# A change to a kernel

A Trainium2 kernel in Tile for eight cores. Each change is traced through the code before it is run; then its result is given, and at the end why.

## The inputs

From the reference program:

~~~python
D_MODEL = 1024
BATCH = 1
SEQ = 128
DEPTH = 1
DEC_BATCH = 1
DEC_SEQ = 512
PAST_LEN = 128
GRID_W = 64
N_FOURIER_GROUPS = 4
FOURIER_GROUP_W = 128
D_FOURIER = N_FOURIER_GROUPS * FOURIER_GROUP_W
N_HEADS = 4
DK_HEAD = 128
DV_HEAD = 256
DK_TOT = N_HEADS * DK_HEAD
DV_TOT = N_HEADS * DV_HEAD
GATE_RANK = 16
GATE_TEMP = 16.0
CHUNK = 32
D_FF = 2816
N_MOD = 9
RMS_EPS = 1e-6
POS_BASE = 10000.0
IN_COLS = D_FOURIER + 2 * DK_TOT + 2 * DV_TOT + 2 * GATE_RANK + 2 * D_MODEL
kernel_name = "hybrid_fnet_gla_macaron_dit_step"
_drawn_inputs = setup_float32
def setup_float32(seed: int = 0) -> dict:
    key = jax.random.key(0)
    ks = jax.random.split(key, 32)
    L, D = DEPTH, D_MODEL
    def nrm(k, shape, scale):
        return jax.random.normal(k, shape, jnp.float32) * scale
    def gain(k, shape):
        return 1.0 + 0.02 * jax.random.normal(k, shape, jnp.float32)
    st_shape = (DEC_BATCH, L, N_HEADS, DK_HEAD, DV_HEAD)
    return {
        "x_prompt": nrm(ks[0], (BATCH, SEQ, D), 1.0),
        "x_sample": nrm(ks[1], (DEC_BATCH, DEC_SEQ, D), 1.0),
        "state_gla_fwd": nrm(ks[2], st_shape, 1.0),
        "state_gla_bwd": nrm(ks[3], st_shape, 1.0),
        "c": nrm(ks[4], (DEC_BATCH, D), 1.0),
        "c_ctx": nrm(ks[5], (D,), 1.0),
        "w_ada": nrm(ks[6], (L, D, N_MOD * D), D ** -0.5),
        "b_ada": nrm(ks[7], (L, N_MOD * D), 0.02),
        "norm_ffn1": gain(ks[8], (L, D)),
        "w_ffn1_gate": nrm(ks[9], (L, D, D_FF), D ** -0.5),
        "w_ffn1_up": nrm(ks[10], (L, D, D_FF), D ** -0.5),
        "w_ffn1_down": nrm(ks[11], (L, D_FF, D), D_FF ** -0.5),
        "norm_mix": gain(ks[12], (L, D)),
        "w_in": nrm(ks[13], (L, D, IN_COLS), D ** -0.5),
        "w_alpha_fwd": nrm(ks[14], (L, GATE_RANK, DK_TOT), GATE_RANK ** -0.5),
        "b_alpha_fwd": nrm(ks[15], (L, DK_TOT), 0.1),
        "w_alpha_bwd": nrm(ks[16], (L, GATE_RANK, DK_TOT), GATE_RANK ** -0.5),
        "b_alpha_bwd": nrm(ks[17], (L, DK_TOT), 0.1),
        "gla_norm": gain(ks[18], (L, DV_TOT)),
        "w_proj_fourier": nrm(ks[19], (L, D_FOURIER, D), D_FOURIER ** -0.5),
        "w_proj_gla": nrm(ks[20], (L, DV_TOT, D), DV_TOT ** -0.5),
        "w_out": nrm(ks[21], (L, D, D), D ** -0.5),
        "norm_ffn2": gain(ks[22], (L, D)),
        "w_ffn2_gate": nrm(ks[23], (L, D, D_FF), D ** -0.5),
        "w_ffn2_up": nrm(ks[24], (L, D, D_FF), D ** -0.5),
        "w_ffn2_down": nrm(ks[25], (L, D_FF, D), D_FF ** -0.5),
        "final_norm": gain(ks[26], (D,)),
    }
def setup_float32(seed=0):
    import zlib
    import numpy as np
    out = dict(_drawn_inputs(seed))
    spreads = {}
    factors = {'state_gla_fwd': 58.955,
     'state_gla_bwd': 49.054,
     'norm_ffn1': 6.811,
     'norm_mix': 3.625,
     'gla_norm': 34.552,
     'norm_ffn2': 20.63,
     'final_norm': 7.837,
     'b_alpha_bwd': 2.691}
    for name, (base, spread) in spreads.items():
        noise = np.random.default_rng([zlib.crc32(name.encode()), seed]).standard_normal(out[name].shape)
        drawn = base * np.exp(spread * noise) if base else spread * noise
        out[name] = __import__('jax').numpy.asarray(drawn.astype(out[name].dtype))
    for name, factor in factors.items():
        out[name] = (out[name] * factor).astype(out[name].dtype)
    return out
def setup_inputs():
    return {k: jnp.asarray(v).astype(jnp.bfloat16) for k, v in setup_float32(0).items()}
~~~

## The kernel

This version passes the check below.

~~~python
import numpy as np
import ml_dtypes
from concourse import mybir
import concourse.bass as bass
ALL8 = ("core_a", "core_b", "hbm")
BF = mybir.dt.bfloat16
F32 = mybir.dt.float32
A = mybir.AluOpType
AF = mybir.ActivationFunctionType
RG = [list(range(8))]
D = 1024
NT = 640
EPS = 1e-6
S1 = (0, 256)
S2 = (256, 256)
PR = (512, 128)
def input_shard_spec():
    return {
        "c": (None, ALL8),
        "c_ctx": (ALL8,),
        "w_ada": (None, ALL8, None),
        "x_prompt": (None, None, ALL8),
        "x_sample": (None, None, ALL8),
        "norm_ffn1": (None, ALL8),
        "norm_mix": (None, ALL8),
        "norm_ffn2": (None, ALL8),
        "final_norm": (ALL8,),
        "gla_norm": (None, ALL8),
        "w_ffn1_gate": (None, None, ALL8),
        "w_ffn1_up": (None, None, ALL8),
        "w_ffn1_down": (None, ALL8, None),
        "w_ffn2_gate": (None, None, ALL8),
        "w_ffn2_up": (None, None, ALL8),
        "w_ffn2_down": (None, ALL8, None),
        "w_proj_fourier": (None, None, ALL8),
        "w_proj_gla": (None, None, ALL8),
        "w_out": (None, ALL8, None),
    }
def _consts():
    bf = ml_dtypes.bfloat16
    c = {}
    t = np.arange(512)
    n_freq = D // 4
    omega = (10000.0 ** (-np.arange(n_freq, dtype=np.float64) / n_freq))
    ra = (t // 64)[:, None] * omega
    ca = (t % 64)[:, None] * omega
    pos = np.concatenate([np.sin(ra), np.cos(ra), np.sin(ca), np.cos(ca)], axis=-1)
    c["pos"] = np.ascontiguousarray(pos.T.reshape(8, 128, 512)).astype(np.float32)
    c["ident"] = np.eye(128).astype(bf)
    w = np.arange(128)
    dw = np.zeros((2, 128, 128))
    for half in range(2):
        wo = half * 64 + np.arange(64)
        ang = 2 * np.pi * np.outer(w, wo) / 128
        dw[half, :, 0:64] = np.cos(ang)
        dw[half, :, 64:128] = -np.sin(ang)
    c["dftw"] = dw.astype(bf)
    ang = 2 * np.pi * (np.outer(t, t) % 512) / 512
    ds = np.stack([np.cos(ang), np.sin(ang)]) / 256.0
    c["dfts"] = np.ascontiguousarray(ds.reshape(2, 4, 128, 512).transpose(2, 0, 1, 3)).astype(bf)
    ang = 2 * np.pi * (np.outer(w, w) % 128) / 128
    dp = np.stack([np.cos(ang), np.sin(ang)]) / 128.0
    c["dftp"] = np.ascontiguousarray(dp.transpose(1, 0, 2)).astype(bf)
    j = np.arange(128)[:, None]
    i = np.arange(128)[None, :]
    M = np.zeros((128, 2, 514))
    le = (j <= i).astype(float)
    ge = (j >= i).astype(float)
    ref = np.where(i < 64, 31, 95)
    M[:, 0, 0:128] = le - (j <= ref)
    M[:, 0, 128:256] = le
    M[:, 0, 256:384] = (j <= 95) - le
    M[:, 0, 384:448] = (j <= 31) - le[:, 0:64]
    M[:, 0, 512] = (j[:, 0] > 95)
    M[:, 0, 513] = 1
    ref = np.where(i < 64, 32, 96)
    M[:, 1, 0:128] = ge - (j >= ref)
    M[:, 1, 128:256] = ge
    M[:, 1, 256:384] = (j >= 32) - ge
    M[:, 1, 448:512] = (j >= 96) - ge[:, 64:128]
    M[:, 1, 512] = (j[:, 0] < 32)
    M[:, 1, 513] = 1
    c["cum"] = (M / 16.0).astype(bf)
    mk = np.zeros((128, 2, 2, 128), np.uint16)
    mk[:, :, 0, :] = (j <= i)[:, None, :]
    mk[:, :, 1, :] = (j >= i)[:, None, :]
    c["mask"] = mk
    sel = np.zeros((8, 128, 8))
    for p in range(8):
        sel[p, :, (p // 2) * 2:(p // 2) * 2 + 2] = 1
    c["sel"] = sel.astype(np.float32)
    return c
def kernel(tc, ins, outs):
    nc = tc.nc
    from contextlib import ExitStack
    es = ExitStack()
    ET = mybir.EngineType
    es.enter_context(tc.manual_schedule(engines={ET.PE, ET.Activation, ET.Pool, ET.SP}))
    C = {k: nc.inline_tensor(v, name="c_" + k) for k, v in _consts().items()}
    c2 = es.enter_context(tc.sbuf_pool(name="cp", bufs=1)).tile([2, 128], BF, name="c2")
    nc.scalar.preload_act_table(AF.Silu)
    nc.sync.dma_start(out=c2[0:1, :], in_=ins["c"][0:1, :])
    nc.sync.dma_start(out=c2[1:2, :], in_=ins["c_ctx"][:].rearrange("(o d) -> o d", o=1))
    pid = nc.sync.partition_id()
    pd = nc.sync.snap(pid * 128, min_val=0, max_val=896)
    hd = nc.sync.snap((pid // 2) * 128, min_val=0, max_val=384)
    hv = nc.sync.snap((pid % 2) * 128, min_val=0, max_val=128)
    hidx = nc.sync.snap(pid // 2, min_val=0, max_val=3)
    par = nc.sync.snap(pid % 2, min_val=0, max_val=1)
    sb = es.enter_context(tc.sbuf_pool(name="sb", bufs=1))
    wk = es.enter_context(tc.sbuf_pool(name="wk", bufs=2))
    dgp = es.enter_context(tc.sbuf_pool(name="dgp", bufs=5))
    pp = es.enter_context(tc.tile_pool(name="pp", bufs=8, space=bass.MemoryType.PSUM))
    def T(shape, dt, name):
        return sb.tile(shape, dt, name=name)
    def ps():
        return pp.tile([128, 512], F32, name="ps", tag="ps")
    def psb():
        return pp.tile([128, 1024], BF, name="psb", tag="ps")
    mm = nc.tensor.matmul
    V = nc.vector
    ACT = nc.scalar.activation
    X = mybir.AxisListType.X
    pend = []
    def ld(t, out, in_, window=None):
        if window is not None:
            while len(pend) > window:
                nc.sync.keepalive_nop([nc.sync.lower_ap(pend.pop(0))])
        nc.sync.dma_start(out=out, in_=in_)
        pend.append(out)
    lda = nc.scalar.dma_start
    ident = T([128, 128], BF, "ident")
    xin = T([128, 5, 128], BF, "xin")
    vrows = T([14, 128], BF, "vrows")
    og = T([128, NT], F32, "og")
    posT = og[:, 0:512]
    wada = T([128, 9, 1024], BF, "wada")
    wada_v = ins["w_ada"][0].rearrange("p (m c) -> p m c", c=1024)
    wg = T([128, 8, 384], BF, "wg")
    wu = T([128, 8, 384], BF, "wu")
    wd = T([128, 3, 1024], BF, "wd")
    nc.gpsimd.memset(wg[:, :, 352:384], 0.0)
    nc.gpsimd.memset(wu[:, :, 352:384], 0.0)
    nc.gpsimd.memset(wd[96:128, 2, :], 0.0)
    lda(out=xin[:, 0:4, :], in_=ins["x_sample"][0].rearrange("(t p) d -> p t d", p=128))
    lda(out=ident[:], in_=C["ident"][:, :])
    lda(out=xin[:, 4, :], in_=ins["x_prompt"][0])
    ld(og, posT, C["pos"][bass.ds(pid, 1), :, :].rearrange("o p t -> (o p) t"))
    ld(wada, wada[:, 0:2, :], wada_v[:, 0:2, :])
    def ld_vecs():
        ld(vrows, vrows[0:9, :], ins["b_ada"][0, :].rearrange("(m c) -> m c", c=1024)[:, bass.ds(pd, 128)])
        for n, k in enumerate(("norm_ffn1", "norm_mix", "norm_ffn2", "gla_norm")):
            ld(vrows, vrows[9 + n:10 + n, :], ins[k][0:1, :])
        ld(vrows, vrows[13:14, :], ins["final_norm"][:].rearrange("(o d) -> o d", o=1))
    def ld_gu(t, k, **kw):
        ld(t, t[:, :, 0:352], ins[k][0].rearrange("(k p) f -> p k f", p=128), **kw)
    def ld_down(k, **kw):
        ld(wd, wd[:, 0:2, :], ins[k][0, 0:256, :].rearrange("(k p) d -> p k d", p=128), **kw)
        ld(wd, wd[0:96, 2, :], ins[k][0, 256:352, :], **kw)
    win_v = ins["w_in"][0].rearrange("(k p) c -> p k c", p=128)
    wf = T([128, 8, 128], BF, "wf")
    dftw = T([128, 128], BF, "dftw")
    wtok = T([128, 8, 288], BF, "wtok")
    wdm = T([128, 8, 5, 128], BF, "wdm")
    wal = T([33, 256], BF, "wal")
    nc.gpsimd.memset(wal[:], 0.0)
    cum = T([128, 2, 514], BF, "cum")
    mask = T([128, 2, 2, 128], mybir.dt.uint16, "mask")
    dftp = T([128, 2, 128], BF, "dftp")
    s0 = T([128, 2, 128], BF, "s0")
    dfts = T([128, 2, 4, 512], BF, "dfts")
    sel = T([128, 8], F32, "sel")
    wpf = T([64, 8, 128], BF, "wpf")
    wpg = T([128, 8, 128], BF, "wpg")
    wo = T([128, 1024], BF, "wo")
    W = dict(window=2)
    ld_gu(wg, "w_ffn1_gate")
    ld_vecs()
    def gate(t):
        nc.gpsimd.memset(t, 0.0)
    def rest_loads():
        ld(wada, wada[:, 2:5, :], wada_v[:, 2:5, :], **W)
        ld(wf, wf[:], win_v[:, :, bass.ds(hd, 128)], **W)
        ld(dftw, dftw[:], C["dftw"][bass.ds(par, 1), :, :].rearrange("o p t -> (o p) t"), **W)
        ld(wtok, wtok[:, :, 0:128], win_v[:, :, bass.ds(pd + 1536, 128)], **W)
        ld(wtok, wtok[:, :, 256:288], win_v[:, :, 3584:3616], **W)
        def ld_dm(n, off):
            ld(wdm, wdm[:, :, n, :], win_v[:, :, bass.ds(off, 128)], **W)
        ld_dm(0, hd + 512)
        ld_dm(1, hd + 1024)
        ld(wal, wal[0:16, 0:128], ins["w_alpha_fwd"][0, :, bass.ds(hd, 128)], **W)
        ld(wal, wal[16:32, 128:256], ins["w_alpha_bwd"][0, :, bass.ds(hd, 128)], **W)
        ld(wal, wal[32:33, 0:128], ins["b_alpha_fwd"][:, bass.ds(hd, 128)], **W)
        ld(wal, wal[32:33, 128:256], ins["b_alpha_bwd"][:, bass.ds(hd, 128)], **W)
        ld_dm(2, pd + 2560)
        ld_dm(3, pd + 3616)
        ld_dm(4, pd + 4640)
        ld(cum, cum[:], C["cum"][:, :, :], **W)
        ld(mask, mask[:], C["mask"][:, :, :, :], **W)
        ld(dftp, dftp[:], C["dftp"][:, :, :], **W)
        ld(sel, sel[:], C["sel"][bass.ds(pid, 1), :, :].rearrange("o p t -> (o p) t"), **W)
        for n, k in enumerate(("state_gla_fwd", "state_gla_bwd")):
            ld(s0, s0[:, n, :], ins[k][0, 0, bass.ds(hidx, 1), :, bass.ds(hv, 128)].rearrange("o p v -> (o p) v"), **W)
        ld(wada, wada[:, 5:9, :], wada_v[:, 5:9, :], **W)
        ld(wpf, wpf[:], ins["w_proj_fourier"][0].rearrange("(r p) c -> p r c", p=64), **W)
        ld(wpg, wpg[:], ins["w_proj_gla"][0].rearrange("(r p) c -> p r c", p=128), **W)
        ld(wo, wo[:], ins["w_out"][0], **W)
        ld(dfts, dfts[:], C["dfts"][:, :, :, :], **W)
    hT = T([128, 8, NT], BF, "hT")
    a2 = T([128, 8, NT], BF, "a2")
    oR = T([128, 8, NT], BF, "oR")
    mR = T([64, 8, NT], BF, "mR")
    stR = T([128, 8, 2, 128], BF, "stR")
    ssR = T([128, 4, 8, 5], F32, "ssR")
    modR = T([128, 8, 9, 2], F32, "modR")
    shR = T([128, 8, 2], BF, "shR")
    ones = T([128, 128], BF, "ones")
    V.memset(ones[:], 1.0)
    mean = T([128, 2], BF, "mean")
    V.memset(mean[:, 0:1], 1.0 / D)
    V.memset(mean[:, 1:2], 1.0 / 256)
    mhalf = T([128, 5], F32, "mhalf")
    nc.gpsimd.memset(mhalf[:], -0.5)
    shared = [t[:] for t in (hT, a2, oR, mR, stR, ssR, modR, shR)]
    cc = es.enter_context(tc.collective(replica_groups=RG, shared_outs=shared, sems=48))
    sems = list(cc.sems)
    def xch(out, in_, **kw):
        s = sems.pop(0)
        inc = cc.remote_dma_broadcast_einops(out, in_, remote_sem=s, **kw)
        cc.wait_inc(s, inc, acquire=[out])
    def gather(out, in_):
        xch(out, in_, repeat="R p f -> S p R f")
    def alltoall(out, in_):
        xch(out, in_, rearrange="R p (S) f -> S p (R) f")
    sc4 = T([128, 2, 2], BF, "sc4")
    vT = T([128, 14], F32, "vT")
    mods = T([128, 9, 2], F32, "mods")
    gsc = T([128, 3, 2], F32, "gsc")
    gts = T([128, 3, 2], F32, "gts")
    modS = T([128, 8, 9, 2], F32, "modS")
    def cond():
        pt = psb()
        nc.tensor.transpose(pt[:, 0:2], c2[:], ident[0:2, 0:2])
        scf = T([128, 2], F32, "scf")
        ACT(scf[:], pt[:, 0:2], AF.Silu)
        V.tensor_copy(sc4[:, :, 0], scf[:])
        V.tensor_tensor(sc4[:, :, 1], scf[:], sc4[:, :, 0], A.subtract)
    def vecs():
        pt = psb()
        nc.tensor.transpose(pt[:, 0:14], vrows[:], ident[0:14, 0:14])
        V.tensor_copy(vT[:], pt[:, 0:14])
    def ada(m0, m1):
        p = ps()
        n = m1 - m0
        for m in range(m0, m1):
            for r in range(8):
                o = ((m - m0) * 8 + r) * 4
                mm(p[:, o:o + 4], wada[:, m, r * 128:(r + 1) * 128], sc4[:].rearrange("p s h -> p (s h)"), start=True, stop=True)
        V.tensor_reduce(modS[:, :, m0:m1, :].rearrange("p r m s -> p m r s"),
                        p[:, 0:n * 32].rearrange("p (m r s h) -> p m r s h", m=n, r=8, s=2), X, A.add)
        alltoall(modR[:, :, m0:m1, :].rearrange("p r m s -> p r (m s)"), modS[:, :, m0:m1, :].rearrange("p r m s -> p r (m s)"))
    def ada_recv(m0, m1):
        n = m1 - m0
        V.tensor_reduce(mods[:, m0:m1, :], modR[:, :, m0:m1, :].rearrange("p r m s -> p m s r"), X, A.add)
        V.tensor_tensor(mods[:, m0:m1, :], mods[:, m0:m1, :], vT[:, m0:m1].unsqueeze(2).to_broadcast([128, n, 2]), A.add)
    def mk_gsc(n):
        V.tensor_scalar(gsc[:, n, :], mods[:, 3 * n + 1, :], 1.0, vT[:, 9 + n:10 + n], A.add, A.mult)
    xT = T([128, NT], F32, "xT")
    hs = T([128, NT], BF, "hs")
    ssl = T([128, 4, 5], F32, "ssl")
    rstd = T([128, 4, 5], F32, "rstd")
    def ssq_cols(p, sq, nt, head):
        for t in range(nt):
            mm(p[:, t:t + 1], sq[:, t * 128:(t + 1) * 128], mean[:, head:head + 1], start=True, stop=True)
    def square(src, w):
        sq = wk.tile([128, 512], BF, name="sq")
        ACT(sq[:, 0:w], src, AF.Square)
        return sq
    def ssq_send(slot, sq, p0, w, head=0):
        t0, nt = p0 // 128, w // 128
        p = ps()
        ssq_cols(p, sq, nt, head)
        V.tensor_scalar(ssl[:, slot, t0:t0 + nt], p[:, 0:nt], EPS / (2 if head else 8), None, A.add)
        gather(ssR[:, slot, :, t0:t0 + nt], ssl[:, slot, t0:t0 + nt])
    def rstd_pre(slot, p0, w, head=False):
        t0, nt = p0 // 128, w // 128
        src = ssR[:, slot, :, t0:t0 + nt]
        if head:
            V.tensor_tensor(src, src, sel[:].unsqueeze(2).to_broadcast([128, 8, nt]), A.mult)
        r = rstd[:, slot, t0:t0 + nt]
        V.tensor_reduce(r, src.rearrange("p r t -> p t r"), X, A.add)
        nc.gpsimd.tensor_tensor(r, r, mhalf[:, 0:nt], A.pow)
        dgs = []
        for t in range(nt):
            dg = dgp.tile([128, 128], BF, name="dg")
            V.tensor_scalar(dg[:], ident[:], rstd[:, slot, t0 + t:t0 + t + 1], None, A.mult)
            dgs.append(dg)
        return dgs
    def rstd_bc(dgs):
        pb = ps()
        for t, dg in enumerate(dgs):
            mm(pb[:, t * 128:(t + 1) * 128], ones[:], dg[:], start=True, stop=True)
        return pb
    def st_of(p0):
        return 1 if p0 >= 512 else 0
    def h_send(n, p0, w, pb):
        st = st_of(p0)
        xr = wk.tile([128, 256], F32, name="xr")
        V.tensor_tensor(xr[:, 0:w], xT[:, p0:p0 + w], pb[:, 0:w], A.mult)
        V.tensor_scalar(hs[:, p0:p0 + w], xr[:, 0:w], gsc[:, n, st:st + 1], mods[:, 3 * n, st:st + 1], A.mult, A.add)
        gather(hT[:, :, p0:p0 + w], hs[:, p0:p0 + w])
    def sum_resid(n, p0, w):
        p = ps()
        for r in range(8):
            mm(p[:, 0:w], ident[:], a2[:, r, p0:p0 + w], start=(r == 0), stop=(r == 7))
        st = st_of(p0)
        V.scalar_tensor_tensor(xT[:, p0:p0 + w], p[:, 0:w], gts[:, n, st:st + 1], xT[:, p0:p0 + w], A.mult, A.add)
    part = T([128, 8, NT], BF, "part")
    hid = T([128, 3, NT], BF, "hid")
    def proj(p, o, wt, f, p0, w):
        for k in range(8):
            mm(p[:, o:o + w], wt[:, k, f * 128:(f + 1) * 128], hT[:, k, p0:p0 + w], start=(k == 0), stop=(k == 7))
    def gu(p0, w, rb=None, bt=None):
        st = st_of(p0)
        groups = [(0, 1), (2,)] if w == 256 else [(0, 1, 2)]
        for fs in groups:
            n = len(fs)
            f0 = fs[0]
            pg = ps()
            for i, f in enumerate(fs):
                proj(pg, i * w, wg, f, p0, w)
            gv = pg[:, 0:n * w].rearrange("p (f w) -> p f w", f=n)
            if n == 1:
                pu, uo = pg, w
            else:
                pu, uo = None, 0
                sgt = None
            sg = wk.tile([128, 512], BF, name="sg")
            sv = sg[:, 0:n * w].rearrange("p (f w) -> p f w", f=n)
            def act_gate():
                if rb is None:
                    ACT(sv, gv, AF.Silu)
                else:
                    tg = wk.tile([128, 512], BF, name="tg")
                    tv = tg[:, 0:n * w].rearrange("p (f w) -> p f w", f=n)
                    V.tensor_tensor(tv, gv, rb.unsqueeze(1).to_broadcast([128, n, w]), A.mult)
                    for i, f in enumerate(fs):
                        ACT(sv[:, i, :], tv[:, i, :], AF.Silu, bias=bt[:, f, 0, st:st + 1])
            if n > 1:
                act_gate()
                yield
                pu = ps()
            for i, f in enumerate(fs):
                proj(pu, uo + i * w, wu, f, p0, w)
            if n == 1:
                act_gate()
            uv = pu[:, uo:uo + n * w].rearrange("p (f w) -> p f w", f=n)
            hv_ = hid[:, f0:f0 + n, p0:p0 + w]
            if rb is None:
                V.tensor_tensor(hv_, uv, sv, A.mult)
            else:
                tu = wk.tile([128, 512], BF, name="tu")
                tv2 = tu[:, 0:n * w].rearrange("p (f w) -> p f w", f=n)
                V.tensor_tensor(tv2, uv, rb.unsqueeze(1).to_broadcast([128, n, w]), A.mult)
                for i, f in enumerate(fs):
                    V.scalar_tensor_tensor(hv_[:, i, :], tv2[:, i, :], bt[:, f, 1, st:st + 1], sv[:, i, :], A.add, A.mult)
            yield
    def evac(n, out, in_):
        if n % 2:
            nc.scalar.copy(out, in_)
        else:
            V.tensor_copy(out, in_)
    def down(p0, w):
        g = 512 // w
        for b in range(8 // g):
            p = ps()
            for i in range(g):
                d = b * g + i
                for f in range(3):
                    mm(p[:, i * w:(i + 1) * w], wd[:, f, d * 128:(d + 1) * 128], hid[:, f, p0:p0 + w], start=(f == 0), stop=(f == 2))
            evac(b, part[:, b * g:(b + 1) * g, p0:p0 + w], p[:].rearrange("p (d w) -> p d w", d=g))
            yield
        alltoall(a2[:, :, p0:p0 + w], part[:, :, p0:p0 + w])
    def run(gen, n=None):
        if n is None:
            for _ in gen:
                pass
        else:
            for _ in range(n):
                next(gen, None)
    sr = T([128, NT], BF, "sr")
    rg = T([128, 3, NT], BF, "rg")
    ega, egb = rg[:, 1, :], rg[:, 2, :]
    QK = T([128, 5, 2, 128], BF, "QK")
    tok = T([128, 5, 288], BF, "tok")
    def fold():
        wfT = T([128, 8, 128], BF, "wfT")
        pf = psb()
        for k in range(8):
            nc.tensor.transpose(pf[:, k * 128:(k + 1) * 128], wf[:, k, :], ident[:])
        V.tensor_copy(wfT[:].rearrange("p a b -> p (a b)"), pf[:])
        yield
        for g in range(2):
            p = ps()
            for k in range(4):
                mm(p[:, k * 128:(k + 1) * 128], wfT[:, g * 4 + k, :], dftw[:], start=True, stop=True)
            nc.scalar.copy(wtok[:, g * 4:g * 4 + 4, 128:256], p[:].rearrange("p (a b) -> p a b", a=4))
    def mix_tok(t):
        p = ps()
        for k in range(8):
            mm(p[:, 0:288], hT[:, k, t * 128:(t + 1) * 128], wtok[:, k, :], start=(k == 0), stop=(k == 7))
        nc.scalar.copy(tok[:, t, :], p[:, 0:288])
    def dmaj(p, n, p0, w):
        for k in range(8):
            mm(p[:, 0:w], wdm[:, k, n, :], hT[:, k, p0:p0 + w], start=(k == 0), stop=(k == 7))
    def mix_qk(p0, w):
        t0, nt = p0 // 128, w // 128
        p = ps()
        dmaj(p, 0, p0, w)
        V.tensor_scalar(QK[:, t0:t0 + nt, 0, :], p[:, 0:w].rearrange("p (t i) -> p t i", i=128), 128.0 ** -0.5, None, A.mult)
        p = ps()
        dmaj(p, 1, p0, w)
        V.tensor_copy(QK[:, t0:t0 + nt, 1, :], p[:, 0:w].rearrange("p (t i) -> p t i", i=128))
    def gate_act(p0, w, src):
        ACT(sr[:, p0:p0 + w], src[0], AF.Silu)
        ACT(ega[:, p0:p0 + w], src[1], AF.Tanh, scale=0.5)
        ACT(egb[:, p0:p0 + w], src[2], AF.Tanh, scale=0.5)
    def mix_rg(p0, w, direct):
        for n in range(3):
            p = ps()
            dmaj(p, 2 + n, p0, w)
            if direct:
                dst = sr[:, p0:p0 + w] if n == 0 else rg[:, n, p0:p0 + w]
                ACT(dst, p[:, 0:w], AF.Tanh if n else AF.Silu, scale=0.5 if n else 1.0)
            else:
                nc.scalar.copy(rg[:, n, p0:p0 + w], p[:, 0:w])
            yield
    aT = T([33, NT], BF, "aT")
    nc.gpsimd.memset(aT[32:33, :], 1.0)
    la = T([128, 5, 256], BF, "la")
    def mix_a(p0, w):
        pa = psb()
        for t in range(w // 128):
            nc.tensor.transpose(pa[0:32, t * 128:(t + 1) * 128], tok[:, p0 // 128 + t, 256:288], ident[:])
        V.tensor_copy(aT[0:32, p0:p0 + w], pa[0:32, 0:w])
    def mix_la(t):
        p = ps()
        mm(p[:, 0:256], aT[:, t * 128:(t + 1) * 128], wal[:], start=True, stop=True)
        ab = wk.tile([128, 256], F32, name="ab")
        ACT(ab[:], p[:, 0:256], AF.Abs)
        ACT(ab[:], ab[:], AF.Exp, scale=-1.0)
        ACT(ab[:], ab[:], AF.Ln, bias=1.0)
        V.scalar_tensor_tensor(la[:, t, :], p[:, 0:256], 0.0, ab[:], A.min, A.subtract)
    mS = T([64, NT], BF, "mS")
    def dft_p():
        p = ps()
        for cs in range(2):
            mm(p[0:64, 0:128], tok[:, 4, 128 + 64 * cs:192 + 64 * cs], dftp[:, cs, :], start=(cs == 0), stop=(cs == 1))
        V.tensor_copy(mS[:, 512:640], p[0:64, 0:128])
        gather(mR[:, :, 512:640], mS[:, 512:640])
    def dft_s():
        p = ps()
        for cs in range(2):
            for k in range(4):
                mm(p[0:64, :], tok[:, k, 128 + 64 * cs:192 + 64 * cs], dfts[:, cs, k, :], start=(cs == 0 and k == 0), stop=(cs == 1 and k == 3))
        V.tensor_copy(mS[:, 0:512], p[0:64, :])
        gather(mR[:, :, 0:512], mS[:, 0:512])
    esc = T([128, 5, 2, 2], F32, "esc")
    E = T([128, 5, 2, 512], BF, "E")
    S = T([128, 5, 2, 128], BF, "S")
    nc.gpsimd.memset(S[:], 0.0)
    kT = T([128, 5, 2, 128], BF, "kT")
    BIG = 3.0e37
    dS = {}
    def skip(t, dr):
        return (dr == 0 and t == 3) or (dr == 1 and t == 0)
    def gla_cum(t):
        p = ps()
        for dr in range(2):
            mm(p[:, 2 * dr:2 * dr + 2], la[:, t, dr * 128:(dr + 1) * 128], cum[:, dr, 512:514], start=True, stop=True)
        pe = p
        for dr in range(2):
            p = ps()
            mm(p[:], la[:, t, dr * 128:(dr + 1) * 128], cum[:, dr, 0:512], start=True, stop=True)
            ACT(E[:, t, dr, :], p[:], AF.Exp)
        ACT(esc[:, t].rearrange("p b c -> p (b c)"), pe[:, 0:4], AF.Exp)
        for c, clamp, x in ((256, True, 1), (384, True, 1), (0, True, 0), (128, False, 0)):
            e = E[:, t, :, c:c + 128]
            m = QK[:, t, x, :].unsqueeze(1).to_broadcast([128, 2, 128])
            if clamp:
                V.scalar_tensor_tensor(e, e, BIG, m, A.min, A.mult)
            else:
                V.tensor_tensor(e, e, m, A.mult)
    def gla_scores(t):
        pk = psb()
        for dr in range(2):
            if not skip(t, dr):
                nc.tensor.transpose(pk[:, dr * 128:(dr + 1) * 128], E[:, t, dr, 256:384], ident[:])
        d0, d1 = (1 if skip(t, 0) else 0), (1 if skip(t, 1) else 2)
        nc.scalar.copy(kT[:, t, d0:d1, :].rearrange("p a b -> p (a b)"), pk[:, d0 * 128:d1 * 128])
        p = ps()
        for dr in range(2):
            iF, iH = (64, 0) if dr == 0 else (0, 64)
            for o, i0 in ((256, iF), (384, iH)):
                mm(p[:, dr * 128 + i0:dr * 128 + i0 + 64], E[:, t, dr, o:o + 128], E[:, t, dr, i0:i0 + 64], start=True, stop=True)
        V.copy_predicated(S[:, t, :, :].rearrange("p a b -> p (a b)"), mask[:, 0, :, :].rearrange("p a b -> p (a b)"), p[:, 0:256])
    def gla_dS(t):
        p = ps()
        for dr in range(2):
            if skip(t, dr):
                continue
            mm(p[:, dr * 128:(dr + 1) * 128], kT[:, t, dr, :], tok[:, t, 0:128], start=True, stop=True)
            d = T([128, 128], BF if t == 4 else F32, f"dS{t}_{dr}")
            V.tensor_scalar(d[:], p[:, dr * 128:(dr + 1) * 128], esc[:, t, dr, 0:1], None, A.mult)
            dS[t, dr] = d
    st = {}
    stb = {(0, 0): s0[:, 0, :], (3, 1): s0[:, 1, :]}
    def gla_step(a, b, dr):
        cur = stb[a, dr] if (a, dr) in ((0, 0), (3, 1)) else st[a, dr]
        nx = T([128, 128], F32, f"st{b}_{dr}")
        V.scalar_tensor_tensor(nx[:], cur, esc[:, a, dr, 1:2], dS[a, dr][:], A.mult, A.add)
        nb = T([128, 128], BF, f"stb{b}_{dr}")
        nc.scalar.copy(nb[:], nx[:])
        st[b, dr] = nx[:]
        stb[b, dr] = nb[:]
    def gla_out(ts):
        p = ps()
        for i, t in enumerate(ts):
            mms = [(tok[:, t, 0:128], S[:, t, 0, :]), (tok[:, t, 0:128], S[:, t, 1, :])]
            if t < 4:
                mms += [(stb[t, 0], E[:, t, 0, 128:256]), (stb[t, 1], E[:, t, 1, 128:256])]
            for n, (l, r) in enumerate(mms):
                mm(p[:, i * 128:(i + 1) * 128], l, r, start=(n == 0), stop=(n == len(mms) - 1))
        p0, w = ts[0] * 128, len(ts) * 128
        sq = square(p[:, 0:w], w)
        V.scalar_tensor_tensor(og[:, p0:p0 + w], p[:, 0:w], vT[:, 12:13], sr[:, p0:p0 + w], A.mult, A.mult)
        return sq
    oS = T([128, NT], BF, "oS")
    def o_send(p0, w, pb):
        V.tensor_tensor(oS[:, p0:p0 + w], og[:, p0:p0 + w], pb[:, 0:w], A.mult)
        gather(oR[:, :, p0:p0 + w], oS[:, p0:p0 + w])
    u = T([128, NT], BF, "u")
    ua = T([128, NT], BF, "ua")
    def branch_a(p0, w):
        p = ps()
        for r in range(8):
            mm(p[:, 0:w], wpf[:, r, :], mR[:, r, p0:p0 + w], start=(r == 0), stop=(r == 7))
        V.scalar_tensor_tensor(ua[:, p0:p0 + w], ega[:, p0:p0 + w], 1.0, p[:, 0:w], A.add, A.mult)
    def branch_b(p0, w):
        p = ps()
        for r in range(8):
            mm(p[:, 0:w], wpg[:, r, :], oR[:, r, p0:p0 + w], start=(r == 0), stop=(r == 7))
        ub = wk.tile([128, 256], BF, name="ub")
        V.scalar_tensor_tensor(ub[:, 0:w], egb[:, p0:p0 + w], 1.0, p[:, 0:w], A.add, A.mult)
        V.tensor_tensor(u[:, p0:p0 + w], ua[:, p0:p0 + w], ub[:, 0:w], A.add)
    def merge(p0, w):
        g = 512 // w
        for b in range(8 // g):
            p = ps()
            for i in range(g):
                d = b * g + i
                mm(p[:, i * w:(i + 1) * w], wo[:, d * 128:(d + 1) * 128], u[:, p0:p0 + w], start=True, stop=True)
            evac(b, part[:, b * g:(b + 1) * g, p0:p0 + w], p[:].rearrange("p (d w) -> p d w", d=g))
        alltoall(a2[:, :, p0:p0 + w], part[:, :, p0:p0 + w])
    rbS = T([128, NT], F32, "rbS")
    def x_send(p0, w):
        s_ = st_of(p0)
        V.tensor_scalar(hs[:, p0:p0 + w], xT[:, p0:p0 + w], gsc[:, 2, s_:s_ + 1], None, A.mult)
        gather(hT[:, :, p0:p0 + w], hs[:, p0:p0 + w])
    def rb_recv(p0, w, pb):
        V.tensor_copy(rbS[:, p0:p0 + w], pb[:, 0:w])
    bt = T([128, 3, 2, 2], F32, "bt")
    shS = T([128, 2], BF, "shS")
    def sh_send():
        V.tensor_copy(shS[:], mods[:, 6, :])
        gather(shR[:], shS[:])
    def sh_proj():
        p = ps()
        for f in range(3):
            for n, wt in enumerate((wg, wu)):
                o = (f * 2 + n) * 2
                for k in range(8):
                    mm(p[:, o:o + 2], wt[:, k, f * 128:(f + 1) * 128], shR[:, k, :], start=(k == 0), stop=(k == 7))
        V.tensor_copy(bt[:].rearrange("p f n s -> p (f n s)"), p[:, 0:12])
    yS = T([128, 5, 128], BF, "yS")
    yR = oR[:].rearrange("p r f -> p (r f)").rearrange("p (t r f) -> p t r f", t=5, r=8)
    def final_out(p0, w, pb):
        yT = wk.tile([128, 256], BF, name="yT")
        V.scalar_tensor_tensor(yT[:, 0:w], xT[:, p0:p0 + w], vT[:, 13:14], pb[:, 0:w], A.mult, A.mult)
        t0, nt = p0 // 128, w // 128
        py = psb()
        for t in range(nt):
            nc.tensor.transpose(py[:, t * 128:(t + 1) * 128], yT[:, t * 128:(t + 1) * 128], ident[:])
        nc.scalar.copy(yS[:, t0:t0 + nt, :], py[:, 0:w].rearrange("p (t i) -> p t i", i=128))
        xch(yR[:, t0:t0 + nt, :, :], yS[:, t0:t0 + nt, :], repeat="R p t f -> S p t R f")
        for t in range(t0, t0 + nt):
            dst = outs[1][0, t * 128:(t + 1) * 128, :] if t < 4 else outs[0][0]
            nc.sync.dma_start(out=dst, in_=yR[:, t].rearrange("p r f -> p (r f)"))
    def warm(n):
        for _ in range(n):
            p = ps()
            mm(p[:], ones[:], dummy[:], start=True, stop=True)
    dummy = T([128, 512], BF, "dummy")
    V.memset(dummy[:], 0.0)
    def xsl(q):
        return xT[:, q[0]:q[0] + q[1]]
    warm(4)
    px = psb()
    for t in range(5):
        nc.tensor.transpose(px[:, t * 128:(t + 1) * 128], xin[:, t, :], ident[:])
    V.tensor_tensor(xT[:, 0:512], px[:, 0:512], posT, A.add)
    nc.scalar.copy(xT[:, 512:640], px[:, 512:640])
    cond()
    warm(4)
    sqa = square(xT[:, 0:512], 512)
    sqb = square(xT[:, 512:640], 128)
    p = ps()
    ssq_cols(p, sqa, 4, 0)
    ssq_cols(p[:, 4:5], sqb, 1, 0)
    V.tensor_scalar(ssl[:, 0, :], p[:, 0:5], EPS / 8, None, A.add)
    gather(ssR[:, 0, :, :], ssl[:, 0, :])
    gate(wu[0:1, 0, 0:1])
    ld_gu(wu, "w_ffn1_up")
    ada(0, 2)
    vecs()
    warm(4)
    dgs = rstd_pre(0, 0, 640)
    ada_recv(0, 2)
    mk_gsc(0)
    pbP = rstd_bc(dgs[4:])
    pbS = rstd_bc(dgs[:4])
    h_send(0, *PR, pbP)
    h_send(0, *S1, pbS[:, 0:256])
    gate(wd[0:1, 0, 0:1])
    ld_down("w_ffn1_down")
    h_send(0, *S2, pbS[:, 256:512])
    gate(wada[0:1, 2, 0:1])
    rest_loads()
    warm(5)
    g0 = gu(*PR)
    run(g0)
    g1 = gu(*S1)
    run(g1, 1)
    run(down(*PR))
    ada(2, 5)
    run(g1, 1)
    ada_recv(2, 5)
    V.tensor_scalar(gts[:, 0, :], mods[:, 2, :], 0.5, None, A.mult)
    mk_gsc(1)
    run(g1)
    sum_resid(0, *PR)
    sq = square(xsl(PR), 128)
    g2 = gu(*S2)
    run(g2, 1)
    ssq_send(1, sq, *PR)
    d1 = down(*S1)
    run(d1, 2)
    dgP = rstd_pre(1, *PR)
    run(d1)
    fd = fold()
    run(fd, 1)
    h_send(1, *PR, rstd_bc(dgP))
    run(g2, 1)
    run(fd)
    run(g2)
    sum_resid(0, *S1)
    sq = square(xsl(S1), 256)
    mix_tok(4)
    mix_qk(*PR)
    ssq_send(1, sq, *S1)
    d2 = down(*S2)
    run(d2, 2)
    mix_a(*PR)
    dg1 = rstd_pre(1, *S1)
    run(d2)
    h_send(1, *S1, rstd_bc(dg1))
    run(mix_rg(*PR, True))
    nc.scalar.preload_act_table_set("natural_log_exp_and_others")
    mix_la(4)
    ada(5, 9)
    dft_p()
    gla_cum(4)
    mix_tok(0)
    sum_resid(0, *S2)
    sq = square(xsl(S2), 256)
    ada_recv(5, 9)
    V.tensor_scalar(gts[:, 1, :], mods[:, 5, :], 0.5, None, A.mult)
    V.tensor_scalar(gts[:, 2, :], mods[:, 8, :], 0.5, None, A.mult)
    mk_gsc(2)
    mix_tok(1)
    ssq_send(1, sq, *S2)
    sh_send()
    gla_scores(4)
    mix_a(*S1)
    mix_qk(*S1)
    dg2 = rstd_pre(1, *S2)
    gla_dS(4)
    sqP = gla_out([4])
    mix_la(0)
    mix_la(1)
    rg1 = mix_rg(*S1, False)
    run(rg1, 1)
    ssq_send(3, sqP, *PR, head=1)
    h_send(1, *S2, rstd_bc(dg2))
    gate(wg[0:1, 0, 0:1])
    ld_gu(wg, "w_ffn2_gate", **W)
    ld_gu(wu, "w_ffn2_up", **W)
    ld_down("w_ffn2_down", **W)
    gather(stR[:, :, 0, :], dS[4, 0][:])
    gather(stR[:, :, 1, :], dS[4, 1][:])
    run(rg1, 1)
    gla_cum(0)
    dgP = rstd_pre(3, *PR, head=True)
    gla_cum(1)
    o_send(*PR, rstd_bc(dgP))
    run(rg1)
    gla_scores(0)
    branch_a(*PR)
    mix_tok(3)
    gla_dS(0)
    gla_scores(1)
    branch_b(*PR)
    mix_tok(2)
    gla_dS(1)
    merge(*PR)
    mix_a(*S2)
    gla_step(0, 1, 0)
    gla_step(1, 2, 0)
    mix_qk(*S2)
    mix_la(3)
    mix_la(2)
    dft_s()
    gla_cum(3)
    sum_resid(1, *PR)
    x_send(*PR)
    sq = square(xsl(PR), 128)
    rg2 = mix_rg(*S2, False)
    run(rg2, 1)
    gla_cum(2)
    ssq_send(2, sq, *PR)
    gla_scores(3)
    run(rg2, 1)
    gla_dS(3)
    dgP = rstd_pre(2, *PR)
    gla_scores(2)
    gla_step(3, 2, 1)
    run(rg2)
    gla_dS(2)
    ACT(sr[:, 0:512], rg[:, 0, 0:512], AF.Silu)
    gla_step(2, 1, 1)
    gla_step(1, 0, 1)
    gla_step(2, 3, 0)
    rb_recv(*PR, rstd_bc(dgP))
    sqa = gla_out([2, 3])
    sqb = gla_out([0, 1])
    ACT(ega[:, 0:512], ega[:, 0:512], AF.Tanh, scale=0.5)
    ACT(egb[:, 0:512], egb[:, 0:512], AF.Tanh, scale=0.5)
    branch_a(0, 512)
    ssq_send(3, sqa, *S2, head=1)
    ssq_send(3, sqb, *S1, head=1)
    sh_proj()
    dga = rstd_pre(3, *S2, head=True)
    dgb = rstd_pre(3, *S1, head=True)
    fg = gu(*PR, rb=rbS[:, 512:640], bt=bt)
    run(fg, 1)
    o_send(*S2, rstd_bc(dga))
    o_send(*S1, rstd_bc(dgb))
    run(fg)
    branch_b(*S2)
    run(down(*PR))
    merge(*S2)
    branch_b(*S1)
    warm(4)
    merge(*S1)
    for dr in range(2):
        o = outs[2 + dr][0, 0].rearrange("h p (x v) -> p h x v", x=2)
        for x in range(2):
            nc.sync.dma_start(out=o[:, :, x, :], in_=stR[:].rearrange("p (h x) a b -> p h x a b", x=2)[:, :, x, dr, :])
    sum_resid(2, *PR)
    sqP = square(xsl(PR), 128)
    sum_resid(1, *S2)
    x_send(*S2)
    sq2 = square(xsl(S2), 256)
    ssq_send(0, sqP, *PR)
    warm(3)
    ssq_send(2, sq2, *S2)
    sum_resid(1, *S1)
    x_send(*S1)
    sq1 = square(xsl(S1), 256)
    warm(3)
    dg2 = rstd_pre(2, *S2)
    dgP = rstd_pre(0, *PR)
    ssq_send(2, sq1, *S1)
    warm(4)
    rb_recv(*S2, rstd_bc(dg2))
    g2 = gu(*S2, rb=rbS[:, 256:512], bt=bt)
    run(g2, 1)
    dg1 = rstd_pre(2, *S1)
    pbP = rstd_bc(dgP)
    run(g2, 1)
    rb_recv(*S1, rstd_bc(dg1))
    run(g2)
    g1 = gu(*S1, rb=rbS[:, 0:256], bt=bt)
    run(g1, 1)
    final_out(*PR, pbP)
    run(down(*S2))
    run(g1)
    sum_resid(2, *S2)
    sq2 = square(xsl(S2), 256)
    warm(3)
    ssq_send(0, sq2, *S2)
    d1 = down(*S1)
    run(d1, 2)
    dg2 = rstd_pre(0, *S2)
    run(d1)
    final_out(*S2, rstd_bc(dg2))
    warm(10)
    sum_resid(2, *S1)
    sq1 = square(xsl(S1), 256)
    warm(4)
    ssq_send(0, sq1, *S1)
    dg1 = rstd_pre(0, *S1)
    warm(10)
    final_out(*S1, rstd_bc(dg1))
    es.close()
~~~

## The check

Each version is built for the chip and then run in the instruction-level simulator with its race detector on. The run must end, and the outputs must be finite and agree with the reference within bounds. A version can fail by a data race, a semaphore race, a deadlock, NaN or inf, wrong values, a read of memory that it has not written, or a refusal by the build. The simulator fills memory that was never written with NaN and refuses most reads of bytes that still belong to an earlier tile. Tile gives a tile its slot at its first write; tiles of one tag take their slots in the order in which the code first writes them, while other ready work may be reordered; a deadlock over slots is found when the kernel is built. The race detector takes semaphore waits and drains, with what follows from them, as order. Queue order serves between TensorE's matmuls and transposes, except in the row-tile case below; on another engine it does not order a compute instruction's write after an earlier compute instruction's read, whatever the distance. It also counts as data races, when nothing orders them, two engines on one PSUM bank and 32-partition quadrant, reads included; two matmuls from different row tiles of one tiling mode into one bank and quadrant; and two Pool instructions in which different Q7 cores both read or both write the same 16 partitions, the cores being counted from each operand's start partition. A wait on an engine's compute instruction covers its earlier compute instructions. Most reads of SBUF or PSUM bytes last written under another tensor's name are refused, padding included.

## Change 1, to the kernel above

~~~diff
--- before.py
+++ after.py
@@ -178,6 +178,9 @@
     ld_vecs()
     def gate(t):
         nc.gpsimd.memset(t, 0.0)
+    def ld_dfts():
+        for i in range(2):
+            ld(dfts, dfts[:, i], C["dfts"][:, i], **W)
     def rest_loads():
         ld(wada, wada[:, 2:5, :], wada_v[:, 2:5, :], **W)
         ld(wf, wf[:], win_v[:, :, bass.ds(hd, 128)], **W)
@@ -205,7 +208,6 @@
         ld(wpf, wpf[:], ins["w_proj_fourier"][0].rearrange("(r p) c -> p r c", p=64), **W)
         ld(wpg, wpg[:], ins["w_proj_gla"][0].rearrange("(r p) c -> p r c", p=128), **W)
         ld(wo, wo[:], ins["w_out"][0], **W)
-        ld(dfts, dfts[:], C["dfts"][:, :, :, :], **W)
     hT = T([128, 8, NT], BF, "hT")
     a2 = T([128, 8, NT], BF, "a2")
     oR = T([128, 8, NT], BF, "oR")
@@ -666,8 +668,8 @@
     sum_resid(0, *S1)
     sq = square(xsl(S1), 256)
     mix_tok(4)
+    ssq_send(1, sq, *S1)
     mix_qk(*PR)
-    ssq_send(1, sq, *S1)
     d2 = down(*S2)
     run(d2, 2)
     mix_a(*PR)
@@ -679,147 +681,160 @@
     mix_la(4)
     ada(5, 9)
     dft_p()
-    gla_cum(4)
-    mix_tok(0)
     sum_resid(0, *S2)
     sq = square(xsl(S2), 256)
+    mix_tok(0)
+    ssq_send(1, sq, *S2)
+    mix_tok(1)
+    gla_cum(4)
+    mix_a(*S1)
+    dg2 = rstd_pre(1, *S2)
+    mix_qk(*S1)
+    mix_la(0)
+    mix_la(1)
+    gla_scores(4)
+    h_send(1, *S2, rstd_bc(dg2))
+    gate(dfts[0:1, 0, 0, 0:1])
+    ld_dfts()
+    ld_gu(wg, "w_ffn2_gate", **W)
+    ld_gu(wu, "w_ffn2_up", **W)
+    ld_down("w_ffn2_down", **W)
+    gla_dS(4)
+    rg1 = mix_rg(*S1, False)
+    run(rg1, 1)
+    sqP = gla_out([4])
+    gla_cum(0)
+    run(rg1, 1)
+    ssq_send(3, sqP, *PR, head=1)
+    gather(stR[:, :, 0, :], dS[4, 0][:])
+    gather(stR[:, :, 1, :], dS[4, 1][:])
+    gla_cum(1)
+    run(rg1)
+    gla_scores(0)
+    mix_tok(3)
+    dgP = rstd_pre(3, *PR, head=True)
+    gla_dS(0)
+    mix_tok(2)
+    gla_scores(1)
+    mix_a(*S2)
+    o_send(*PR, rstd_bc(dgP))
+    mix_qk(*S2)
+    gla_dS(1)
+    mix_la(3)
+    mix_la(2)
+    gla_step(0, 1, 0)
+    gla_step(1, 2, 0)
+    branch_a(*PR)
+    branch_b(*PR)
+    dft_s()
+    gla_cum(3)
+    merge(*PR)
+    gla_cum(2)
+    rg2 = mix_rg(*S2, False)
+    run(rg2, 1)
+    gla_scores(3)
+    run(rg2, 1)
+    gla_dS(3)
+    gla_scores(2)
+    sum_resid(1, *PR)
+    gla_step(3, 2, 1)
+    run(rg2)
+    gla_dS(2)
+    x_send(*PR)
+    ACT(sr[:, 0:512], rg[:, 0, 0:512], AF.Silu)
+    gla_step(2, 1, 1)
+    gla_step(1, 0, 1)
+    gla_step(2, 3, 0)
     ada_recv(5, 9)
     V.tensor_scalar(gts[:, 1, :], mods[:, 5, :], 0.5, None, A.mult)
     V.tensor_scalar(gts[:, 2, :], mods[:, 8, :], 0.5, None, A.mult)
     mk_gsc(2)
-    mix_tok(1)
-    ssq_send(1, sq, *S2)
     sh_send()
-    gla_scores(4)
-    mix_a(*S1)
-    mix_qk(*S1)
-    dg2 = rstd_pre(1, *S2)
-    gla_dS(4)
-    sqP = gla_out([4])
-    mix_la(0)
-    mix_la(1)
-    rg1 = mix_rg(*S1, False)
-    run(rg1, 1)
-    ssq_send(3, sqP, *PR, head=1)
-    h_send(1, *S2, rstd_bc(dg2))
-    gate(wg[0:1, 0, 0:1])
-    ld_gu(wg, "w_ffn2_gate", **W)
-    ld_gu(wu, "w_ffn2_up", **W)
-    ld_down("w_ffn2_down", **W)
-    gather(stR[:, :, 0, :], dS[4, 0][:])
-    gather(stR[:, :, 1, :], dS[4, 1][:])
-    run(rg1, 1)
-    gla_cum(0)
-    dgP = rstd_pre(3, *PR, head=True)
-    gla_cum(1)
-    o_send(*PR, rstd_bc(dgP))
-    run(rg1)
-    gla_scores(0)
-    branch_a(*PR)
-    mix_tok(3)
-    gla_dS(0)
-    gla_scores(1)
-    branch_b(*PR)
-    mix_tok(2)
-    gla_dS(1)
-    merge(*PR)
-    mix_a(*S2)
-    gla_step(0, 1, 0)
-    gla_step(1, 2, 0)
-    mix_qk(*S2)
-    mix_la(3)
-    mix_la(2)
-    dft_s()
-    gla_cum(3)
-    sum_resid(1, *PR)
-    x_send(*PR)
-    sq = square(xsl(PR), 128)
-    rg2 = mix_rg(*S2, False)
-    run(rg2, 1)
-    gla_cum(2)
-    ssq_send(2, sq, *PR)
-    gla_scores(3)
-    run(rg2, 1)
-    gla_dS(3)
-    dgP = rstd_pre(2, *PR)
-    gla_scores(2)
-    gla_step(3, 2, 1)
-    run(rg2)
-    gla_dS(2)
-    ACT(sr[:, 0:512], rg[:, 0, 0:512], AF.Silu)
-    gla_step(2, 1, 1)
-    gla_step(1, 0, 1)
-    gla_step(2, 3, 0)
-    rb_recv(*PR, rstd_bc(dgP))
     sqa = gla_out([2, 3])
     sqb = gla_out([0, 1])
+    sqP = square(xsl(PR), 128)
+    sh_proj()
+    p = ps()
+    ssq_cols(p, sqb, 2, 1)
+    ssq_cols(p[:, 2:4], sqa, 2, 1)
+    V.tensor_scalar(ssl[:, 3, 0:4], p[:, 0:4], EPS / 2, None, A.add)
+    gather(ssR[:, 3, :, 0:4], ssl[:, 3, 0:4])
     ACT(ega[:, 0:512], ega[:, 0:512], AF.Tanh, scale=0.5)
     ACT(egb[:, 0:512], egb[:, 0:512], AF.Tanh, scale=0.5)
+    ssq_send(2, sqP, *PR)
     branch_a(0, 512)
-    ssq_send(3, sqa, *S2, head=1)
-    ssq_send(3, sqb, *S1, head=1)
-    sh_proj()
-    dga = rstd_pre(3, *S2, head=True)
-    dgb = rstd_pre(3, *S1, head=True)
+    dgs = rstd_pre(3, 0, 512, head=True)
+    warm(3)
+    pbS = rstd_bc(dgs)
+    o_send(*S2, pbS[:, 256:512])
+    o_send(*S1, pbS[:, 0:256])
+    dgP = rstd_pre(2, *PR)
+    warm(2)
+    rb_recv(*PR, rstd_bc(dgP))
     fg = gu(*PR, rb=rbS[:, 512:640], bt=bt)
-    run(fg, 1)
-    o_send(*S2, rstd_bc(dga))
-    o_send(*S1, rstd_bc(dgb))
     run(fg)
     branch_b(*S2)
+    branch_b(*S1)
+    merge(*S2)
+    merge(*S1)
     run(down(*PR))
-    merge(*S2)
-    branch_b(*S1)
-    warm(4)
-    merge(*S1)
     for dr in range(2):
         o = outs[2 + dr][0, 0].rearrange("h p (x v) -> p h x v", x=2)
         for x in range(2):
             nc.sync.dma_start(out=o[:, :, x, :], in_=stR[:].rearrange("p (h x) a b -> p h x a b", x=2)[:, :, x, dr, :])
-    sum_resid(2, *PR)
-    sqP = square(xsl(PR), 128)
     sum_resid(1, *S2)
     x_send(*S2)
     sq2 = square(xsl(S2), 256)
-    ssq_send(0, sqP, *PR)
     warm(3)
     ssq_send(2, sq2, *S2)
     sum_resid(1, *S1)
     x_send(*S1)
     sq1 = square(xsl(S1), 256)
-    warm(3)
+    warm(2)
     dg2 = rstd_pre(2, *S2)
-    dgP = rstd_pre(0, *PR)
     ssq_send(2, sq1, *S1)
-    warm(4)
+    warm(2)
     rb_recv(*S2, rstd_bc(dg2))
     g2 = gu(*S2, rb=rbS[:, 256:512], bt=bt)
     run(g2, 1)
     dg1 = rstd_pre(2, *S1)
-    pbP = rstd_bc(dgP)
     run(g2, 1)
     rb_recv(*S1, rstd_bc(dg1))
     run(g2)
-    g1 = gu(*S1, rb=rbS[:, 0:256], bt=bt)
+    sum_resid(2, *PR)
+    sqP = square(xsl(PR), 128)
+    T1, T0 = (128, 128), (0, 128)
+    g1 = gu(*T1, rb=rbS[:, 128:256], bt=bt)
     run(g1, 1)
-    final_out(*PR, pbP)
-    run(down(*S2))
+    ssq_send(0, sqP, *PR)
+    d2 = down(*S2)
+    run(d2, 2)
+    dgP = rstd_pre(0, *PR)
+    run(d2)
     run(g1)
+    final_out(*PR, rstd_bc(dgP))
+    g0 = gu(*T0, rb=rbS[:, 0:128], bt=bt)
+    run(g0, 1)
     sum_resid(2, *S2)
     sq2 = square(xsl(S2), 256)
+    run(down(*T1))
+    ssq_send(0, sq2, *S2)
+    run(g0)
+    dg2 = rstd_pre(0, *S2)
     warm(3)
-    ssq_send(0, sq2, *S2)
-    d1 = down(*S1)
-    run(d1, 2)
-    dg2 = rstd_pre(0, *S2)
-    run(d1)
+    run(down(*T0))
     final_out(*S2, rstd_bc(dg2))
-    warm(10)
-    sum_resid(2, *S1)
-    sq1 = square(xsl(S1), 256)
+    sum_resid(2, *T1)
+    sq1 = square(xsl(T1), 128)
     warm(4)
-    ssq_send(0, sq1, *S1)
-    dg1 = rstd_pre(0, *S1)
-    warm(10)
-    final_out(*S1, rstd_bc(dg1))
+    ssq_send(0, sq1, *T1)
+    sum_resid(2, *T0)
+    sq0 = square(xsl(T0), 128)
+    warm(3)
+    ssq_send(0, sq0, *T0)
+    dg1 = rstd_pre(0, *T1)
+    final_out(*T1, rstd_bc(dg1))
+    dg0 = rstd_pre(0, *T0)
+    warm(4)
+    final_out(*T0, rstd_bc(dg0))
     es.close()
~~~

### Trace

1. Hunks in order.
 - `ld_dfts()` is added: two SP loads into `dfts[:, 0]` and `dfts[:, 1]`, with window 2.
 - The single `dfts` load leaves `rest_loads`.
 - `ssq_send(1, sq, *S1)` moves ahead of `mix_qk(*PR)`.
 - The large hunk reorders the mixer: `gate` now targets `dfts`, and the `w_ffn2_*` loads follow it. The `ada_recv(5, 9)` group, which writes `mods[:, 5:9]`, `gts[:, 1]`, `gts[:, 2]` and `gsc[:, 2]`, stays in place as context while other calls move around it. The two sample head sums become one exchange in `ssR[:, 3, :, 0:4]`.
 - `sqa`, `sqb` and `sqP` overlap in tag `sq`. Both merges move before `down(*PR)`.
 - The tail splits S1 into T1 = (128, 128) and T0 = (0, 128).

2. Loads. Does `dfts[:, i]` match its source? The inline constant is [128, 2, 4, 512], so each slice is [128, 4, 512] on both sides, and the two together cover the tile before `dft_s()`. The `gate` memset writes one element on Pool before the first load and the load overwrites it; Tile orders that overlap. The removed `gate(wg...)` only delayed a load: the last FFN1 reads of `wg` and `wu` are in `gu(*S2)` and of `wd` in `down(*S2)`, all written earlier in the code, and Tile records those reads against the new writes. This closes.

3. Semaphores. `sems=48`, one popped per exchange. Up to and including `ssq_send(1, sq, *S2)` there are 16. Then `h_send` S2 17, head PR 18, `stR` 20, `o_send` PR 21, `dft_s` 22, `merge` PR 23, `x_send` PR 24, `sh_send` 25, joint head sum 26, `ssq_send(2)` PR 27, two `o_send` 29, two merges 31, `down` PR 32, S2 and S1 `x_send` with their sums 36, final PR sum 37, `down` S2 38, PR output 39, `down` T1 40, S2 sum 41, `down` T0 42, S2 output 43, T1 and T0 sums 45, their outputs 47. That is 47 of 48, each a distinct semaphore.

4. Tag `sq`, two slots. `sqa = gla_out([2, 3])`, `sqb = gla_out([0, 1])`, then `sqP = square(xsl(PR))` needs a third. Does it hang? The Activation write of `sqP` waits for the release of `sqb`, whose last reader is `ssq_cols(p, sqb, 2, 1)` on PE. Before it on PE is `sh_proj()`. `sh_proj` needs `shR`, `wg` and `wu`; none of these depends on an Activation instruction at or after `sqP`. PE reaches the `sqb` read and frees the slot, so no cycle exists.

5. Who writes each scalar operand of the moved calls before its first read? The group that prepares modulation is:
`ada_recv(5, 9)`
`V.tensor_scalar(gts[:, 1, :], mods[:, 5, :], 0.5, None, A.mult)`
`mk_gsc(2)`
Formerly it stood soon after `dft_p()`, ahead of `sum_resid(1, *PR)`. In the new order the sequence is `merge(*PR)`, `gla_cum(2)`, `rg2`, `gla_scores(3)`, `gla_dS(3)`, `gla_scores(2)`, `sum_resid(1, *PR)`, `gla_step(3, 2, 1)`, `gla_dS(2)`, `x_send(*PR)`, the Silu, three steps, and only then `ada_recv(5, 9)`.

6. Run `sum_resid(1, *PR)` with numbers: n = 1, p0 = 512, w = 128, so `st_of(512)` is 1. Its Vector instruction is
`V.scalar_tensor_tensor(xT[:, p0:p0 + w], p[:, 0:w], gts[:, n, st:st + 1], xT[:, p0:p0 + w], A.mult, A.add)`
It reads `gts[:, 1, 1:2]`. Is there any earlier write of those bytes? `gts` is [128, 3, 2] F32 with a slot of its own. The only write above this point is `V.tensor_scalar(gts[:, 0, :], mods[:, 2, :], ...)`, which covers `gts[:, 0, :]`. The write of `gts[:, 1, :]` comes later in the code. Nothing has filled that column.

7. Could reordering rescue it? The Vector engine is absent from the manual engine list, so its ready work may move. Dependencies, however, are recorded as the code traces: the read of `gts[:, 1, 1:2]` precedes the write, which becomes a write-after-read edge. The write is held behind the read, so every schedule reads the unwritten column.

8. The same question for `x_send(*PR)`: it computes
`V.tensor_scalar(hs[:, p0:p0 + w], xT[:, p0:p0 + w], gsc[:, 2, s_:s_ + 1], None, A.mult)`
with `s_` = 1. `gsc[:, 2, :]` is written only by `mk_gsc(2)`, now below. `mk_gsc(0)` and `mk_gsc(1)` fill indices 0 and 1. This is a second unwritten operand. If execution continued, the NaN fill would enter `xT[:, 512:640]`, be sent in `hT`, and reach the FFN2 prompt path.

9. Cross-core reuse in the remaining moves. `merge(*PR)` overwrites peers' `a2` prompt columns only after `oR` from every peer, which follows their `sum_resid(0, *PR)`. `final_out(*PR, ...)` writes `yR[:, 4]`, flat 4096 to 5119 of `oR`, inside ranks 6 and 7. It needs every peer's `ssq_send(0, sqP, *PR)`, after their `down(*PR)`, and both `branch_b` calls now precede that on PE. These orders hold.

10. The tail. `gu(*T1)` with w = 128 uses the one group (0, 1, 2): 384 of 512 columns in a bank, with two yields, matching `run(g1, 1)` and `run(g1)`. `down(*T1)` has g = 4 and two blocks. `ssR[:, 0, :, 1:2]` and `0:1` have the one-column shape that PR uses. PSUM tiles still come from eight slots, and `pbS` is freed by Vector reads in the two `o_send` calls, with no later PE dependence. Nothing fails here.

11. Weighing: slots, semaphore count, loads and remote reuse close. The read of `gts[:, 1, 1:2]` in `sum_resid(1, *PR)` before any write is certain on every schedule and comes ahead of the read of `gsc[:, 2, 1:2]`. The forecast is a failure by reading memory that was never written; NaN downstream would be its consequence.

Verdict before the run: it reads memory that it has not written, or goes out of bounds (chance of passing: 3 in 100).

### Result

The version read memory that it had not written, or went out of bounds.

~~~text
concourse.bass_interp.WorkerFailure: Worker process crashed during simulation: 2 (exit code 1), 4 (exit code 1), 5 (exit code 1), 6 (exit code 1), 8 (exit code 1)
Worker 2 raised RuntimeError: Attempt to read data for sbuf tensor gts_177 (id: 44) accessed memory that's uninitialized
(The other workers' errors are in this exception's `raised`, and on stderr.)
~~~

## Trying a fix

Steps 6 and 7 found this fault: worker 2's `gts_177` is `gts`, whose column `gts[:, 1, 1:2]` `sum_resid(1, *PR)` reads unwritten. Moving the four-line group from `ada_recv(5, 9)` through `mk_gsc(2)` above that call also mends step 8's `gsc[:, 2, 1:2]`; `sh_send()` can stay.

~~~diff
--- before.py
+++ after.py
@@ -737,4 +737,8 @@
     gla_dS(3)
     gla_scores(2)
+    ada_recv(5, 9)
+    V.tensor_scalar(gts[:, 1, :], mods[:, 5, :], 0.5, None, A.mult)
+    V.tensor_scalar(gts[:, 2, :], mods[:, 8, :], 0.5, None, A.mult)
+    mk_gsc(2)
     sum_resid(1, *PR)
     gla_step(3, 2, 1)
@@ -746,8 +750,4 @@
     gla_step(1, 0, 1)
     gla_step(2, 3, 0)
-    ada_recv(5, 9)
-    V.tensor_scalar(gts[:, 1, :], mods[:, 5, :], 0.5, None, A.mult)
-    V.tensor_scalar(gts[:, 2, :], mods[:, 8, :], 0.5, None, A.mult)
-    mk_gsc(2)
     sh_send()
     sqa = gla_out([2, 3])
~~~

The group now writes both operands before `sum_resid(1, *PR)` and `x_send(*PR)` read them, and its own input was sent by `ada(5, 9)` long before. It adds no tile, PSUM slot or exchange, so 47 of 48 semaphores stand. The remaining risk is a fault later in the reordered mixer or tail, which the stopped run never reached; the recount of remote reuse there finds none, so a pass is likely. Chance of passing: 90 in 100.

The patched version passed the check.

The pass confirms that the four lines above `sum_resid(1, *PR)` close both early reads, and that nothing behind them fails the check; the patched version was not run on a chip. The patch cures the fault, since both factors now get their values first. It keeps every other move of change 1 and gives up only the late place of those four lines. They could also stand higher, anywhere after `dft_p()`.

## Why change 1 failed

The rule that decides the case comes from the check's own text: a version can fail by a read of memory that it has not written. It applies to the bytes read, so the early write of `gts[:, 0, :]` does not cover index 1.

Before the change the group stood above `sum_resid(1, *PR)` and `x_send(*PR)`, and that order alone protected both.

A chip would be harmed: by the code, leftover SBUF bytes would multiply the residual added to `xT[:, 512:640]`, and a second stale factor would scale the sent `hs`. Not run on a chip.

The trace in hindsight. Step 6 decided it, by substituting n, p0 and st into `sum_resid` and listing the earlier writes of `gts`; step 7 ruled out a rescuing schedule. The recount agrees: 47 exchanges against 48 semaphores, and flat 4096 to 5119 of `oR` in ranks 6 and 7. The second fault, that of step 8, stood in the failing code, but the run stopped before reporting it; the patched version lacks it, since `mk_gsc(2)` now precedes `x_send(*PR)`. That pass, with the merged head sum, three `sq` tiles and the split tail kept, settles the doubts of steps 2, 3, 4, 9 and 10 for the simulator.

To carry over. When calls are reordered around a block that prepares per-call scalars, put each call's arguments into its indices and check that exactly that column, not merely the tile, is written earlier in the code.
